# A change to a kernel

A Trainium2 kernel in Tile. Each change is traced through the code before it is run; then its result is given, and at the end why.

## The inputs

From the reference program:

~~~python
D_MODEL = 1024
BATCH = 1
SEQ = 512
DEPTH = 1
PLE_DIM = 256
POOL_WIDTH = D_MODEL // 2
POOL_GROUPS = 4
POOL_GROUP_DIM = POOL_WIDTH // POOL_GROUPS
POOL_WINDOWS = (2, 4, 8, 16)
SB_HEAD_DIM = 64
SB_HEADS = (D_MODEL // 2) // SB_HEAD_DIM
SB_WIDTH = SB_HEADS * SB_HEAD_DIM
Q_BLOCK = 128
N_BRANCHES = 2
OFF_Q = POOL_WIDTH
OFF_K = OFF_Q + SB_WIDTH
OFF_V = OFF_K + SB_WIDTH
OFF_GATE = OFF_V + SB_WIDTH
IN_WIDTH = OFF_GATE + N_BRANCHES * D_MODEL
N_GROUPS = 4
EXPERTS_PER_GROUP = 8
TOP_K_IN_GROUP = 2
D_EXPERT = D_MODEL // 2
LN_EPS = 1e-5
DEEPNORM_ALPHA = (2.0 * DEPTH) ** 0.25
DEEPNORM_BETA = (8.0 * DEPTH) ** -0.25
kernel_name = "hybrid_pool_stickbreak_hmoe_deepnorm"
_drawn_inputs = setup_inputs
def setup_inputs(seed: int = 0) -> dict:
    key = jax.random.key(seed)
    ks = jax.random.split(key, 24)
    L, D = DEPTH, D_MODEL
    def nrm(k, shape, scale):
        return jax.random.normal(k, shape, jnp.float32) * scale
    col_scale = jnp.concatenate([
        jnp.ones((POOL_WIDTH + 2 * SB_WIDTH,), jnp.float32),
        jnp.full((SB_WIDTH,), DEEPNORM_BETA, jnp.float32),
        jnp.ones((N_BRANCHES * D,), jnp.float32)])
    return {
        "x": nrm(ks[0], (BATCH, SEQ, D), 1.0),
        "p": nrm(ks[1], (DEPTH, BATCH, SEQ, PLE_DIM), 1.0),
        "w_in": nrm(ks[2], (L, D, IN_WIDTH), D ** -0.5) * col_scale,
        "w_pool": nrm(ks[3], (L, POOL_GROUPS, POOL_GROUP_DIM, POOL_GROUP_DIM), POOL_GROUP_DIM ** -0.5),
        "pool_scale": 1.0 + nrm(ks[4], (L, POOL_WIDTH), 0.1),
        "w_pu": nrm(ks[5], (L, POOL_WIDTH, D), DEEPNORM_BETA * POOL_WIDTH ** -0.5),
        "w_au": nrm(ks[6], (L, SB_WIDTH, D), DEEPNORM_BETA * SB_WIDTH ** -0.5),
        "w_o": nrm(ks[7], (L, D, D), DEEPNORM_BETA * D ** -0.5),
        "ln1_g": 1.0 + nrm(ks[8], (L, D), 0.02),
        "ln1_b": nrm(ks[9], (L, D), 0.02),
        "w_rg": nrm(ks[10], (L, D, N_GROUPS), D ** -0.5),
        "b_rg": nrm(ks[11], (L, N_GROUPS), 0.01),
        "w_re": nrm(ks[12], (L, N_GROUPS, D, EXPERTS_PER_GROUP), D ** -0.5),
        "b_re": nrm(ks[13], (L, N_GROUPS, EXPERTS_PER_GROUP), 0.01),
        "w_eg": nrm(ks[14], (L, N_GROUPS, EXPERTS_PER_GROUP, D, D_EXPERT), DEEPNORM_BETA * D ** -0.5),
        "w_eu": nrm(ks[15], (L, N_GROUPS, EXPERTS_PER_GROUP, D, D_EXPERT), DEEPNORM_BETA * D ** -0.5),
        "w_ed": nrm(ks[16], (L, N_GROUPS, EXPERTS_PER_GROUP, D_EXPERT, D), DEEPNORM_BETA * D_EXPERT ** -0.5),
        "w_pg": nrm(ks[17], (L, D, D), D ** -0.5),
        "w_pp": nrm(ks[18], (L, PLE_DIM, D), DEEPNORM_BETA * PLE_DIM ** -0.5),
        "ln2_g": 1.0 + nrm(ks[19], (L, D), 0.02),
        "ln2_b": nrm(ks[20], (L, D), 0.02),
    }
def setup_inputs(seed=0):
    import zlib
    import numpy as np
    out = dict(_drawn_inputs(seed))
    spreads = {}
    factors = {'pool_scale': 4.084,
     'ln1_g': 2.983,
     'ln1_b': 2.861,
     'b_rg': 29.469,
     'b_re': 23.484,
     'ln2_g': 8.039,
     'ln2_b': 8.368}
    for name, (base, spread) in spreads.items():
        noise = np.random.default_rng([zlib.crc32(name.encode()), seed]).standard_normal(out[name].shape)
        drawn = base * np.exp(spread * noise) if base else spread * noise
        out[name] = jnp.asarray(drawn.astype(out[name].dtype))
    for name, factor in factors.items():
        out[name] = (out[name] * factor).astype(out[name].dtype)
    return out
~~~

## The kernel

This version passes the check below. Parts that the changes do not touch are left out, as marked.

~~~python
import math
from contextlib import ExitStack
import numpy as np
import concourse.bass as bass
import concourse.tile as tile
from concourse import mybir
from concourse.bass import ds
from concourse._compat import with_exitstack
F32 = mybir.dt.float32
F32R = mybir.dt.float32r
U32 = mybir.dt.uint32
I32 = mybir.dt.int32
AF = mybir.ActivationFunctionType
OP = mybir.AluOpType
AX = mybir.AxisListType
NOSYNC = mybir.DependencyInfo(mybir.DependencyClass.NoSync, mybir.DependencyReason.DATA)
S, D = 512, 1024
NT = S // 128
KD = D // 128
HEADS, DH = 8, 64
WINDOWS = (2, 4, 8, 16)
E, FE = 32, 512
LAG = 3
FIXED, BIG, CAP = 3, 13, 64
KINDS = ("pm" "pp" "qqq" "pppp" "m")
ALPHA = 2.0 ** 0.25
EPS = 1e-5
@with_exitstack
def layer_kernel(ctx: ExitStack, tc: tile.TileContext, x, p, w_in, w_pool, pool_scale, w_pu, w_au,
# ... lines 30 to 35 left out
    def rows_bcast(ap, n):
        return bass.AP(tensor=ap.tensor, offset=ap.offset, ap=[[0, 128], [1, n]])
    cst = ctx.enter_context(tc.tile_pool(name="cst", bufs=1))
    big = ctx.enter_context(tc.tile_pool(name="big", bufs=8, side="right"))
    ps = ctx.enter_context(tc.tile_pool(name="ps", bufs=1, space=bass.MemoryType.PSUM))
    def s8(shape, dt, name):
        return big.tile(shape, dt, name=name, tag="s8")
    def mm(name="mm"):
        return ps.tile([128, 512], F32, name=name, tag="mm", bufs=4)
    def zz(name="zz"):
        return ps.tile([128, 512], F32, name=name, tag="zz", bufs=2)
    def tt(name="tt"):
        return ps.tile([128, 512], F32, name=name, tag="tt", bufs=2)
    ident = cst.tile([128, 128], F32, name="ident")
    ones = cst.tile([128, 128], F32R, name="ones")
    strict = cst.tile([128, 128], F32R, name="strict")
    onef = ones.bitcast(F32)
    nc.vector.memset(onef, 1.0)
    nc.gpsimd.affine_select(ident, onef, pattern=[[1, 128]], compare_op=OP.is_equal, fill=0.0,
                            base=0, channel_multiplier=-1)
    nc.gpsimd.affine_select(strict, onef, pattern=[[1, 128]], compare_op=OP.is_gt, fill=0.0,
                            base=0, channel_multiplier=-1)
    iota_e = cst.tile([128, E], F32, name="iota_e")
    nc.gpsimd.iota(iota_e, pattern=[[1, E]], base=0, channel_multiplier=0,
                   allow_small_or_imprecise_dtypes=True)
    iota_c = cst.tile([128, CAP], F32, name="iota_c")
    nc.gpsimd.iota(iota_c, pattern=[[1, CAP]], base=1, channel_multiplier=0,
                   allow_small_or_imprecise_dtypes=True)
    ecol = cst.tile([128, 1], F32, name="ecol")
    nc.gpsimd.iota(ecol, pattern=[[0, 1]], base=0, channel_multiplier=1, allow_small_or_imprecise_dtypes=True)
    mhalf = cst.tile([128, 1], F32, name="mhalf")
    nc.vector.memset(mhalf, -0.5)
    rcnt = cst.tile([128, 16], F32, name="rcnt")
# ... lines 69 to 71 left out
    wst_cm = tc.tile_pool(name="wst", bufs=2, side="right")
    wst = wst_cm.__enter__()
    att_cm = tc.tile_pool(name="att", bufs=1)
# ... lines 75 to 87 left out
    def wload(i):
        if i < len(wlist):
            src, a, b = wlist[i]
            wraw[i] = wst.tile([128, a, b], F32, name="wraw")
            nc.sync.dma_start(wraw[i], src)
    def wparts(i):
        if i < len(wlist):
            _, a, b = wlist[i]
            if i < len(wlist) - 1:
                hi, lo = (wst.tile([128, a, b], F32R, name=n) for n in ("whi", "wlo"))
            else:
                hi, lo = (res.tile([128, a, b], F32R, name=n, tag="x1", bufs=4) for n in ("whi", "wlo"))
# ... lines 100 to 108 left out
    def wnext():
        i = wpos[0]
        wpos[0] += 1
        wload(i + 2)
        wparts(i + 1)
        return wsplit.pop(i)
    def mm3(o, lh, ll, rh, rl, start, stop):
        nc.tensor.matmul(o, lh, rh, start=start, stop=False)
        nc.tensor.matmul(o, lh, rl, start=False, stop=False)
        nc.tensor.matmul(o, ll, rh, start=False, stop=stop)
    def warm(n):
        o = tt("warm_ps")
        for _ in range(n):
            nc.tensor.matmul(o[:, :128], ident, ident, start=True, stop=True)
    xth = [s8([128, 4, S], F32R, f"xth{i}") for i in range(2)]
    xtl = [s8([128, 4, S], F32R, f"xtl{i}") for i in range(2)]
    xrs = [att.tile([128, 2, D], F32, name="xr", tag="at", bufs=2) for _ in range(2)]
    def turn_x(tb, halves=(0, 1)):
        xr = xrs[tb // 2][:, tb % 2]
        for h in halves:
            pt = tt("xT_ps")
            for k in range(4):
                nc.tensor.transpose(pt[:, k * 128:(k + 1) * 128],
                                    xr[:, (4 * h + k) * 128:(4 * h + k + 1) * 128], ident)
            dst = xth[h][:, :, tb * 128:(tb + 1) * 128]
            src = pt.rearrange("p (k t) -> p k t", k=4)
            nc.scalar.activation(dst, src, AF.Copy)
            nc.vector.tensor_sub(xtl[h][:, :, tb * 128:(tb + 1) * 128], src, dst.bitcast(F32))
    def proj_block(o, hi, lo, c):
        for k in range(KD):
            mm3(o, hi[:, k, c * 128:(c + 1) * 128], lo[:, k, c * 128:(c + 1) * 128],
                xth[k // 4][:, k % 4, :], xtl[k // 4][:, k % 4, :], k == 0, k == KD - 1)
    LOW, HIGH = slice(0, DH), slice(DH, 128)
    qhl, khh, klo = [None] * HEADS, [None] * HEADS, [None] * 4
    def qk_tile(name, tag):
        wide = tag in ("u", "s0", "s1")
        bufs = {"qk": 10, "u": 2, "pooled": 2}.get(tag, 1)
        t = att.tile([128, 16 + S if wide else S], F32R, name=name, tag=tag, bufs=bufs)
        return t[:, :S]
    def proj_qk(half):
        hi, lo = wnext()
# ... lines 150 to 160 left out
        hi, lo = wnext()
# ... lines 162 to 174 left out
    v = att.tile([128, NT, 512], F32, name="v")
# ... lines 176 to 178 left out
    def att_front(h, tb):
# ... lines 180 to 185 left out
        l = att.tile([128, S], F32, name="l", bufs=2)
        sp = att.tile([128, S], F32, name="sp", bufs=4)
# ... lines 188 to 201 left out
    def att_back(h, tb, a):
        n = (tb + 1) * 128
        hp = h // 2
        if tb == 0:
            at_t[h] = att.tile([128, NT, S], F32, name="at", bufs=2)
        pt = tt("aT_ps")
# ... lines 208 to 219 left out
        hi = att.tile([128, S], F32R, name="aoh", tag="qk", bufs=10)
        lo = att.tile([128, S], F32R, name="aol", tag="qk", bufs=10)
# ... lines 222 to 225 left out
    def proj_gates():
        for c2 in range(8):
            hi, lo = wnext()
            if c2 % 2 == 0:
                g = s8([128, 4, S], F32, "gate")
                gates.append(g)
            for c in range(2):
                o = mm()
                proj_block(o, hi, lo, c)
                nc.scalar.activation(g[:, (c2 % 2) * 2 + c], o, AF.Copy)
                yield
    poh, pol = [None] * 4, [None] * 4
    def pool_mix():
        wp = att.tile([128, 4, 128], F32, name="wp")
        nc.sync.dma_start(wp, w_pool[0].rearrange("g c d -> c g d"))
        psc = att.tile([128, 4], F32, name="psc")
        nc.sync.dma_start(psc, pool_scale[0].rearrange("(g c) -> c g", c=128))
        pooled = {}
        def window(g, u):
            w = WINDOWS[g]
            cur, step, n = u, 1, 0
            while step < w:
                nxt = att.tile([128, 16 + S], F32, name=f"s{n % 2}", bufs=1)
# ... lines 249 to 252 left out
            m = att.tile([128, S], F32, name="pooled", bufs=2)
# ... lines 254 to 258 left out
        def mix(g):
            o = mm()
            nc.tensor.matmul(o, wp[:, g], pooled[g], start=True, stop=True)
            hi = att.tile([128, S], F32R, name="poh", bufs=4)
            lo = att.tile([128, S], F32R, name="pol", bufs=4)
            nc.scalar.activation(hi, o, AF.Copy, scale=psc[:, g:g + 1])
            nc.vector.scalar_tensor_tensor(lo, o, psc[:, g:g + 1], hi.bitcast(F32), op0=OP.mult, op1=OP.subtract)
            poh[g], pol[g] = hi, lo
        for g in range(4):
# ... lines 268 to 271 left out
            u = att.tile([128, 16 + S], F32, name="u", bufs=2)
# ... lines 273 to 282 left out
        for _ in range(4):
# ... lines 284 to 289 left out
        for _ in range(3):
# ... lines 291 to 294 left out
    ov = [mm() for _ in range(NT)]
    def proj_v(tb, kk, parts, ks=range(4)):
        ts = slice(tb * 128, (tb + 1) * 128)
        for k in ks:
            mm3(ov[tb], xth[kk][:, k, ts], xtl[kk][:, k, ts], parts[0][:, k], parts[1][:, k],
                kk == 0 and k == 0, kk == 1 and k == 3)
    with tc.manual_schedule():
        wraw[0] = wst.tile([128, 4, 512], F32, name="wraw")
        first = [wst.tile([128, 4, 512], F32R, name=n) for n in ("whi", "wlo")]
# ... lines 304 to 307 left out
        for tb in range(1, NT):
# ... lines 309 to 313 left out
        for k, eng in zip(range(4), (nc.vector, nc.gpsimd, nc.vector, nc.gpsimd)):
# ... lines 315 to 322 left out
        for tb in range(NT):
# ... lines 324 to 329 left out
        parts = wnext()
        for tb in range(NT):
            proj_v(tb, 1, parts)
            nc.scalar.activation(v[:, tb], ov[tb], AF.Copy)
    for _ in proj_qk(0):
# ... lines 335 to 346 left out
    for _ in f:
        pass
    merged = [s8([128, 2, KD, 128], F32R, "merged") for _ in range(NT)]
    for half in range(2):
        for br, (w, ah, al) in enumerate(((wpu, poh, pol), (wau, aoh, aol))):
            hi, lo = wnext()
            for c in range(4):
                g = gates[2 * br + half][:, c]
                sg = nc.scalar.activation(g, g, AF.Sigmoid)
                for le in last_exp[-8:]:
                    tc.add_manual_dep(sg.ins, le.ins.name, NOSYNC, reason="activation tables")
# ... lines 358 to 370 left out
    res = ctx.enter_context(tc.tile_pool(name="res", bufs=1))
    x1, acc = {}, {}
    def new_acc(b):
        t = res.tile([128, 2, D], F32, name="acc", bufs=2)
        for i in range(2):
            acc[b + i] = t[:, i]
    for b in (0, 2):
        new_acc(b)
    slp = ctx.enter_context(tc.tile_pool(name="slp", bufs=1))
    lnt_cm = tc.tile_pool(name="lnt", bufs=1)
    lnt = lnt_cm.__enter__()
    xtp_cm = tc.tile_pool(name="xtp", bufs=2)
    more_cm = tc.tile_pool(name="more", bufs=2, side="right")
    xtp = xtp_cm.__enter__()
    for tb in range(NT):
        nc.sync.dma_start(acc[tb], x2[tb * 128:(tb + 1) * 128])
    gb1 = s8([128, 2, D], F32, "gb1")
    gq, bq = (slp.tile([128, KD], F32, name=n) for n in ("gq", "bq"))
# ... lines 389 to 391 left out
    wrr = lnt.tile([128, KD, 36], F32, name="wrr")
# ... lines 393 to 395 left out
    rbias = lnt.tile([128, 36], F32, name="rbias")
    nc.sync.dma_start(rbias[:, :4], rows_bcast(b_rg, 4))
    nc.sync.dma_start(rbias[:, 4:], rows_bcast(b_re, E))
    gcol = lnt.tile([128, KD], F32, name="gcol")
    bcol = lnt.tile([128, KD], F32, name="bcol")
# ... lines 401 to 425 left out
    NU = len(units)
# ... lines 427 to 435 left out
    def expert(u, i):
        by_rank, r = [(g[0], g[1] + k) for g in units[u] for k in range(g[2])][i]
        if not by_rank:
            return r
        if (u, i) not in numbers:
            numbers[u, i] = nc.values_load(order[0:1, r:r + 1], engines=(mybir.EngineType.SP,), min_val=0, max_val=E - 1,
                                           skip_runtime_bounds_check_because="an expert's number")
        return numbers[u, i]
    def source(i):
        w, (u, n), ks = elist[i][:3]
        return w[ds(expert(u, n), 1)].rearrange("e p k f -> (e p) k f")[:, ks]
    FIRST = [(0, "s8"), (1, "s8"), (2, "s8"), (4, "wraw"), (5, "whi"), (6, "wlo"), (8, "wraw"), (9, "s8"), (10, "s8"),
# ... lines 448 to 451 left out
    def load_chunk(i, tag):
# ... lines 453 to 456 left out
        else:
            pool = more if tag == "more" else res if tag == "acc" else wst
            ew[i] = pool.tile([128, a, b], F32, name="ew", tag=tag, bufs=2)
# ... lines 460 to 465 left out
    def eload_first(n):
        while len(ew) < n:
            load_chunk(*FIRST[len(ew)])
    free, done, kept, keep = [], [0], [0], [0]
    def eload_past(n):
        while done[0] < n:
            tag = room_of[done[0]]
            done[0] += 1
            if tag == "s8" and kept[0] < keep[0]:
                kept[0] += 1
            elif tag != "acc":
                free.append(tag)
        while free and len(ew) < len(elist):
            load_chunk(sequence[len(ew)], free.pop(0))
    def give_back():
        free.extend(["s8"] * kept[0])
        kept[0] = keep[0] = 0
        eload_past(done[0])
    def norm_scale(pool, st):
        mv = pool.tile([128, 2], F32, name="mv", bufs=2)
        rs = pool.tile([128, 2], F32, name="rs", bufs=2)
        nc.vector.bn_aggr(mv, st)
        nc.vector.tensor_scalar(rs[:, :1], mv[:, 1:2], EPS, None, op0=OP.add)
        nc.gpsimd.tensor_tensor(rs[:, :1], rs[:, :1], mhalf, op=OP.pow)
        return rs, mv
    posm = cst.tile([128, NT, E], F32, name="posm")
    comb = cst.tile([128, NT, E], F32, name="comb")
    msk = cst.tile([128, NT, E], F32R, name="msk")
    ranked = {}
    order = cst.tile([128, E], I32, name="order")
    room = cst.tile([128, E], F32, name="room")
    x1T, lts = {}, {}
    def split_transpose(dst, src, between=None):
        for h in range(2):
            pt = tt("x1T_ps")
            for k in range(4):
                nc.tensor.transpose(pt[:, k * 128:(k + 1) * 128],
                                    src[:, (4 * h + k) * 128:(4 * h + k + 1) * 128], ident)
            pt = pt.rearrange("p (k t) -> p k t", k=4)
            nc.scalar.activation(dst[:, 0, 4 * h:4 * h + 4], pt, AF.Copy)
            nc.vector.tensor_sub(dst[:, 1, 4 * h:4 * h + 4], pt, dst[:, 0, 4 * h:4 * h + 4].bitcast(F32))
            if between and not h:
                between()
    def turn(tb, between=None):
        x1T[tb] = xtp.tile([128, 2, KD, 128], F32R, name="x1T")
        split_transpose(x1T[tb], acc[tb], between)
    def route(tb):
        lp = zz("lg_ps")
        for k in range(KD):
            if k == KD - 1:
                for kl in range(KD):
                    nc.tensor.matmul(lp[:36, :128], wr2[:, kl, :36], x1T[tb][:, 1, kl], start=False, stop=False)
            nc.tensor.matmul(lp[:72, :128], wr2[:, k], x1T[tb][:, 0, k], start=k == 0, stop=k == KD - 1)
        lt = (cst, lnt)[tb % 2].tile([72, 128], F32, name="lt")
        nc.scalar.activation(lt, lp[:72, :128], AF.Copy)
        lts[tb] = lt
    def fold_logits(o, tb):
        nc.tensor.matmul(o[:, tb % 2 * 40:tb % 2 * 40 + 40], lts[tb], fold[:72], start=True, stop=True)
    def t4(n, name, dt=F32):
        return lnt.tile([128, NT, n], dt, name=name)
    def bc(ap, shape):
        return ap.to_broadcast(shape)
    lg, gm, m8 = t4(40, "lg"), t4(8, "gm"), t4(8, "m8")
    sel = lnt.tile([128, NT, E], F32, name="sel", tag="wrr")
    oh = lnt.tile([128, 2, NT, E], F32, name="oh")
    oh1, oh2 = oh[:, 0], oh[:, 1]
    gi, i8, gif, e12, pen = t4(8, "gi", U32), t4(8, "i8", U32), t4(1, "gif"), t4(2, "e12"), t4(4, "pen")
    def choose(lp, b):
        n = slice(b, b + 2)
        nc.vector.tensor_add(lg[:, n], lp[:, :80].rearrange("p (b c) -> p b c", b=2), bc(lbias[:, None], [128, 2, 40]))
        for tb in range(b, b + 2):
            nc.vector.max(gm[:, tb], lg[:, tb, :8])
        for tb in range(b, b + 2):
            nc.vector.max_index(gi[:, tb], gm[:, tb], lg[:, tb, :8])
        nc.vector.tensor_copy(gif[:, n], gi[:, n, :1])
        nc.vector.tensor_tensor(pen[:, n], bc(iota_e[:, None, :4], [128, 2, 4]), bc(gif[:, n], [128, 2, 4]),
                                op=OP.not_equal)
        nc.vector.scalar_tensor_tensor(sel[:, n].rearrange("p b (g e) -> p b g e", g=4),
                                       bc(pen[:, n, :, None], [128, 2, 4, 8]), -1.0e30,
                                       lg[:, n, 8:].rearrange("p b (g e) -> p b g e", g=4), op0=OP.mult, op1=OP.add)
        for tb in range(b, b + 2):
            nc.vector.max(m8[:, tb], sel[:, tb])
        for tb in range(b, b + 2):
            nc.vector.max_index(i8[:, tb], m8[:, tb], sel[:, tb])
        nc.vector.tensor_copy(e12[:, n], i8[:, n, :2])
        io = bc(iota_e[:, None, :], [128, 2, E])
        nc.vector.tensor_tensor(oh1[:, n], io, bc(e12[:, n, :1], [128, 2, E]), op=OP.is_equal)
        nc.vector.tensor_tensor(oh2[:, n], io, bc(e12[:, n, 1:], [128, 2, E]), op=OP.is_equal)
        nc.vector.tensor_add(msk[:, n], oh1[:, n], oh2[:, n])
    def place(b):
        pp = zz("pos_ps")
        n = slice(b, b + 2)
        nc.tensor.matmul(pp[:, :2 * E], strict, msk[:, n].rearrange("p b e -> p (b e)"), start=True, stop=False)
        for tb in range(b):
            nc.tensor.matmul(pp[:, :2 * E], ones, bc(msk[:, tb:tb + 1], [128, 2, E]), start=False, stop=False)
        nc.tensor.matmul(pp[:, E:2 * E], ones, msk[:, b], start=False, stop=True)
        nc.vector.scalar_tensor_tensor(posm[:, n].rearrange("p b e -> p (b e)"), pp[:, :2 * E], 1.0,
                                       msk[:, n].rearrange("p b e -> p (b e)").bitcast(F32), op0=OP.add, op1=OP.mult)
    def count_tokens():
        ct = zz("ct_ps")
        for tb in range(NT):
            nc.tensor.matmul(ct[:, :E], ones, msk[:, tb], start=tb == 0, stop=tb == NT - 1)
        key, own = (lnt.tile([128, E], F32, name=n, tag=t) for n, t in (("key", "rbias"), ("own", "lbias")))
        kcol, rcol = (lnt.tile([128, 1], F32, name=n, tag=t) for n, t in (("kcol", "pen"), ("rcol", "e12")))
        nc.vector.scalar_tensor_tensor(key, ct[:, :E], float(E), iota_e, op0=OP.mult, op1=OP.subtract)
        nc.vector.tensor_scalar(key[:, :FIXED], key[:, :FIXED], -1.0e5, None, op0=OP.add)
        nc.vector.tensor_mul(own[:E], key[:E], ident[:E, :E])
        nc.vector.tensor_reduce(kcol[:E], own[:E], axis=AX.X, op=OP.add)
        nc.vector.tensor_scalar(own[:E], key[:E], kcol[:E], None, op0=OP.is_gt)
        nc.vector.tensor_reduce(rcol[:E], own[:E], axis=AX.X, op=OP.add)
        nc.vector.tensor_scalar(key[:E], iota_e[:E], rcol[:E], None, op0=OP.is_equal)
        return ct, key, rcol
    def rank(ct, at, rcol):
        o = zz("rk_ps")
        nc.tensor.matmul(o[:, :E], ecol[:E].to_broadcast([E, 128]), at[:E], start=True, stop=True)
        nc.tensor.matmul(o[:, E:2 * E], rcol[:E].to_broadcast([E, 128]), ident[:E, :E], start=True, stop=True)
        nc.vector.tensor_copy(order, o[:, :E])
        rk, over = (lnt.tile([128, E], F32, name=n, tag=t) for n, t in (("rk", "fold"), ("over", "i8")))
        nc.vector.tensor_copy(rk, o[:, E:2 * E])
        nc.vector.tensor_scalar(room, rk, BIG - 0.5, float(CAP // 2), op0=OP.is_lt, op1=OP.mult)
        nc.vector.tensor_scalar(over, rk, E - FIXED - 0.5, float(CAP // 2), op0=OP.is_gt, op1=OP.mult)
        nc.vector.scalar_tensor_tensor(room, room, float(CAP // 2), over, op0=OP.add, op1=OP.add)
        nc.vector.tensor_sub(over, ct[:, :E], room)
        countf = lnt.tile([128, 1], F32, name="countf")
        nc.vector.tensor_reduce(countf, over, axis=AX.X, op=OP.max)
        nc.vector.tensor_scalar(countf, countf, 0.0, None, op0=OP.max)
        nc.vector.tensor_copy(count, countf)
        return rk
    def weigh():
        dd, sp = (lnt.tile([128, NT, 5], F32, name=n, tag=t) for n, t in (("dd", "gi"), ("sgp", "stats")))
        sm, rc, gp = t4(5, "sgm"), t4(4, "rc"), t4(1, "gp")
        nc.vector.tensor_sub(dd[:, :, :4], lg[:, :, :4], bc(gm[:, :, :1], [128, NT, 4]))
        nc.vector.tensor_sub(dd[:, :, 4:], m8[:, :, 0:1], m8[:, :, 1:2])
        nc.scalar.activation(sp, dd, AF.Sigmoid)
        nc.scalar.activation(sm, dd, AF.Sigmoid, scale=-1.0)
        nc.vector.reciprocal(rc, sm[:, :, :4])
        nc.vector.tensor_mul(rc, sp[:, :, :4], rc)
        nc.vector.tensor_reduce(gp.rearrange("p b o -> p (b o)"), rc, axis=AX.X, op=OP.add)
        nc.vector.reciprocal(gp, gp)
        w2 = lnt.tile([128, 2, NT, 1], F32, name="w2")
        nc.vector.tensor_mul(w2[:, 0], sp[:, :, 4:], gp)
        nc.vector.tensor_mul(w2[:, 1], sm[:, :, 4:], gp)
        full = [128, 2, NT, E]
        t = lnt.tile(full, F32, name="by_two", tag="G")
        nc.vector.tensor_mul(t, oh, bc(w2, full))
        nc.vector.tensor_add(comb, t[:, 0], t[:, 1])
        return w2
    def relabel(rk, w2):
        full = [128, 2, NT, E]
        t, u = (lnt.tile(full, F32, name=n) for n in ("by_rank", "by_slot"))
        r2, s2 = (lnt.tile([128, 2, NT, 1], F32, name=n) for n in ("r2", "s2"))
        nc.vector.tensor_mul(t, oh, bc(rk[:, None, None, :], full))
        nc.vector.tensor_reduce(r2.rearrange("p i b o -> p (i b o)"), t.rearrange("p i b e -> p (i b) e"), axis=AX.X,
                                op=OP.add)
        nc.vector.tensor_mul(u, oh, bc(posm[:, None], full))
        nc.vector.tensor_reduce(s2.rearrange("p i b o -> p (i b o)"), u.rearrange("p i b e -> p (i b) e"), axis=AX.X,
                                op=OP.add)
        nc.vector.tensor_tensor(t, bc(iota_e[:, None, None, :], full), bc(r2, full), op=OP.is_equal)
        for x in (s2, w2):
            v = cst.tile([128, NT, E], F32, name="ranked", tag="lt" if x is w2 else "msk")
            nc.vector.tensor_mul(u, t, bc(x, full))
            nc.vector.tensor_add(v, u[:, 0], u[:, 1])
            ranked[x is w2] = v
    count = cst.tile([128, 1], I32, name="count")
    stats = lnt.tile([128, NT, 2, 6], F32, name="stats")
    def out_proj(tb, half, o, parts, ks=range(KD)):
        for k in ks:
            hi, lo = parts[k // 4]
            mm3(o[tb], merged[tb][:, 0, k], merged[tb][:, 1, k], hi[:, k % 4], lo[:, k % 4], k == 0, k == KD - 1)
    def residual(tb, half, o):
        cs = slice(half * 512, (half + 1) * 512)
        nc.vector.scalar_tensor_tensor(acc[tb][:, cs], acc[tb][:, cs], ALPHA, o[tb], op0=OP.mult, op1=OP.add)
        nc.vector.bn_stats(stats[:, tb, half], acc[tb][:, cs])
    scales = {}
    halves = (slice(0, 512), slice(512, 1024))
    def moments(tb):
        scales[tb] = norm_scale(lnt, stats[:, tb])
    def shift(tb):
        rs, mv = scales[tb]
        nc.vector.tensor_scalar(rs[:, 1:], mv[:, :1], rs[:, :1], -1.0, op0=OP.mult, op1=OP.mult)
    def normalise(tb):
        rs, _ = scales[tb]
        for cs in halves:
            nc.scalar.activation(acc[tb][:, cs], acc[tb][:, cs], AF.Identity, scale=rs[:, :1], bias=rs[:, 1:])
    def turned(t, h):
        return t.rearrange("p (k m) -> p m k", k=KD)[:, 64 * h:64 * h + 64]
    def keep_high(tb, hs=(0, 1)):
        if 0 in hs:
            x1[tb] = res.tile([128, 2, D], F32R, name="x1", bufs=4)
        for h in hs:
            nc.scalar.activation(turned(x1[tb][:, 0], h), acc[tb][:, halves[h]].rearrange("p (m k) -> p m k", k=KD), AF.Copy)
    def keep_low(tb, h, eng):
        eng.tensor_sub(turned(x1[tb][:, 1], h), acc[tb][:, halves[h]].rearrange("p (m k) -> p m k", k=KD),
                       turned(x1[tb][:, 0], h).bitcast(F32))
    o = [mm() for _ in range(NT)]
    parts = [wnext() for _ in range(2)]
    eload_first(3)
    for kk in range(2):
        for tb in range(NT):
            out_proj(tb, 0, o, parts, range(4 * kk, 4 * kk + 4))
    for tb in range(NT):
        residual(tb, 0, o)
    ob = tt("rb_ps")
    for k in range(KD):
        nc.tensor.matmul(ob[:, :36], bcol[:, k:k + 1].to_broadcast([128, 128]), wrr[:, k], start=k == 0,
                         stop=k == KD - 1)
    lbias = lnt.tile([128, 40], F32, name="lbias")
    nc.vector.memset(lbias, -3.0e38)
    nc.vector.tensor_add(lbias[:, :4], rbias[:, :4], ob[:, :4])
    nc.vector.tensor_add(lbias[:, 8:], rbias[:, 4:], ob[:, 4:36])
    nc.vector.tensor_mul(wrr, wrr, gcol[:, :, None].to_broadcast([128, KD, 36]))
    wr2 = lnt.tile([128, KD, 72], F32R, name="wr2")
    nc.scalar.activation(wr2[:, :, :36], wrr, AF.Copy)
    nc.vector.tensor_sub(wr2[:, :, 36:], wrr, wr2[:, :, :36].bitcast(F32))
    fold = lnt.tile([128, 40], F32, name="fold")
    nc.vector.memset(fold, 0.0)
    nc.vector.tensor_add(fold[:, :4], ident[:, :4], ident[:, 36:40])
    nc.vector.tensor_add(fold[:, 8:], ident[:, 4:36], ident[:, 40:72])
    o = [mm() for _ in range(NT)]
    parts = [wnext() for _ in range(2)]
    eload_first(7)
    xgs = {}
    def slots_and_weights(u):
        c = 0
        for by_rank, first, n, cap in units[u]:
            yield [t[:, :, first:first + n] for t in ((ranked[False], ranked[True]) if by_rank else (posm, comb))] + [
                n, cap, slice(c, c + n * cap)]
            c += n * cap
    def one_hots(G, us, b):
        for i, u in enumerate(us):
            for pos, _, n, cap, cs in slots_and_weights(u):
                shape = [128, 2, n, cap]
                nc.vector.tensor_tensor(G[:, :, i, cs].rearrange("p b (e c) -> p b e c", e=n),
                                        iota_c[:, None, None, :cap].to_broadcast(shape),
                                        pos[:, b:b + 2, :, None].to_broadcast(shape), op=OP.is_equal)
    def gather(G, o, kb, tbs):
        whole = len(tbs) == NT
        n = G[0].shape[2] * 128
        for kx in range(2):
            cs = slice((2 * kb + kx) * 128, (2 * kb + kx + 1) * 128)
            for tb in tbs:
                for i in range(2):
                    nc.tensor.matmul(o[:, kx * 256:kx * 256 + n], x1[tb][:, i, cs],
                                     G[tb // 2][:, tb % 2].rearrange("p u s -> p (u s)"),
                                     start=whole and tb == i == 0,
                                     stop=tb == NT - 1 and i == 1 and (whole or kx == 1))
    def open_bank(o):
        nc.tensor.matmul(o, strict[:, :1].to_broadcast([128, 128]), strict[:, None].to_broadcast([128, 4, 128]),
                         start=True, stop=False)
    def slots_of(us):
        for j in us:
            xgs[j] = slp.tile([128, KD, 128], F32, name="xg", bufs=2)
    def keep_slots(us, o, kb):
        o = o.rearrange("p (k e s) -> p k e s", k=2, e=2)
        for i in range(2):
            k = 2 * kb + i
            nc.scalar.activation(xgs[us[0]][:, k], o[:, i, 0], AF.Identity, scale=gq[:, k:k + 1], bias=bq[:, k:k + 1])
            if len(us) > 1:
                nc.vector.tensor_scalar(xgs[us[1]][:, k], o[:, i, 1], gq[:, k:k + 1], bq[:, k:k + 1], op0=OP.mult,
                                        op1=OP.add)
    def weights_of(j):
        if j < NU - 1:
            Gw = ex.tile([128, NT, 128], F32, name="Gw", tag="yh", bufs=2)
        else:
            Gw = outs[1][:, 0, :512].rearrange("p (b s) -> p b s", b=NT)
        for pos, com, n, cap, cs in slots_and_weights(j):
            shape = [128, NT, n, cap]
            G4 = Gw[:, :, cs].rearrange("p b (e c) -> p b e c", e=n)
            nc.vector.tensor_tensor(G4, iota_c[:, None, None, :cap].to_broadcast(shape),
                                    pos[:, :, :, None].to_broadcast(shape), op=OP.is_equal)
            nc.vector.tensor_mul(G4, G4, com[:, :, :, None].to_broadcast(shape))
        return Gw
    def turn_one_hots(Gw):
        o = tt("gt_ps")
        for tb in range(NT):
            nc.tensor.transpose(o[:, tb * 128:(tb + 1) * 128], Gw[:, tb], ident)
        Gt = slp.tile([128, S], F32R, name="Gt", bufs=1)
        ws = slp.tile([128, 1], F32, name="ws", bufs=1)
        nc.vector.tensor_scalar(Gt, o, 0.0, None, op0=OP.is_gt)
        nc.vector.tensor_reduce(ws, o, axis=AX.X, op=OP.add)
        return Gt, ws
    def renew(tb):
        if tb % 2 == 0:
            new_acc(tb)
        hi, lo = (x1[tb][:, i].rearrange("p (k m) -> p m k", k=KD).bitcast(F32) for i in range(2))
        nc.vector.tensor_add(acc[tb].rearrange("p (m k) -> p m k", k=KD), hi, lo)
        nc.vector.tensor_mul(acc[tb], acc[tb], gb1[:, 0])
        nc.vector.tensor_add(acc[tb], acc[tb], gb1[:, 1])
        nc.scalar.activation(acc[tb], acc[tb], AF.Copy, scale=ALPHA)
    def inner(j, n, o, ks):
        ne = n_experts[j]
        for k in ks:
            for i, cs in columns[j]:
                nc.tensor.matmul(o[cs], xgs[j][:, k, cs],
                                 ew[chunk0[j] + ne * (2 * n + k // 4) + i][:, k % 4], start=k == 0, stop=k == KD - 1)
            if k % 4 == 3:
                eload_past(chunk0[j] + ne * (2 * n + k // 4 + 1))
    with tc.manual_schedule():
        G = [lnt.tile([128, 2, 1, 128], F32R, name="G")]
# ... lines 765 to 777 left out
        shift(1)
        out_proj(2, 1, o, parts, range(0, 2))
        route(0)
        normalise(1)
        out_proj(2, 1, o, parts, range(2, 6))
        turn(1)
        keep_high(0)
        lg2 = zz("lg2_ps")
        fold_logits(lg2, 0)
        out_proj(2, 1, o, parts, range(6, 8))
        eload_first(10)
        residual(2, 1, o)
        moments(2)
        keep_low(0, 0, pool)
        keep_low(0, 1, dve)
        shift(2)
        out_proj(3, 1, o, parts, range(0, 2))
        route(1)
        normalise(2)
        out_proj(3, 1, o, parts, range(2, 3))
        fold_logits(lg2, 1)
        choose(lg2, 0)
        out_proj(3, 1, o, parts, range(3, 8))
        eload_first(13)
        residual(3, 1, o)
# ... lines 803 to 805 left out
        keep_high(1, (0,))
        shift(3)
        normalise(3)
        xs = [mm("xg_ps") for _ in range(4)]
        for o in xs:
            open_bank(o)
        route(2)
        keep_high(1, (1,))
        keep_low(1, 0, pool)
        keep_low(1, 1, dve)
        one_hots(G[0], (0,), 0)
        turn(3)
        keep_high(2)
        keep_low(2, 0, pool)
        route(3)
        xtp_cm.__exit__(None, None, None)
        more = more_cm.__enter__()
        eload_first(16)
        lg2 = zz("lg2_ps")
        fold_logits(lg2, 2)
        fold_logits(lg2, 3)
        for kb in range(2):
            gather(G, xs[kb], kb, (0, 1))
        keep_high(3)
        keep_low(2, 1, dve)
        choose(lg2, 2)
        keep_low(3, 0, pool)
        place(2)
        keep_low(3, 1, dve)
        eload_first(17)
        for kb in range(2, 4):
            gather(G, xs[kb], kb, (0, 1))
        G.append(lnt.tile([128, 2, 1, 128], F32R, name="G", tag="wr2"))
        one_hots(G[1], (0,), 2)
        counted = count_tokens()
        slots_of((0,))
        for kb in range(4):
            gather(G, xs[kb], kb, (2, 3))
            keep_slots((0,), xs[kb], kb)
            if kb == 1:
                first = mm()
                rk = rank(*counted)
            if kb:
                inner(0, 0, first, range(2 * kb - 2, 2 * kb))
        inner(0, 0, first, range(6, 8))
        relabel(rk, weigh())
    lnt_cm.__exit__(None, None, None)
    ex_cm = tc.tile_pool(name="ex", bufs=1)
    ex = ex_cm.__enter__()
    def pair(j, other, extra):
        last = j == NU - 1
        m = range(j + 1, min(j + 3, NU)) if j % 2 == 0 else None
        def embed(i):
            for _ in range(extra[i]):
                next(emb)
            keep[0] = KEEP.get((j, i), keep[0])
        h = ex.tile([128, FE], F32, name="h", bufs=1)
        four = n_experts[j] == 4
        def scatter():
            if other:
                next(other)
                next(other)
        for n in range(2):
            if j or n:
                o = mm()
                inner(j, n, o, range(KD // 2))
                embed(2 * n)
                if four:
                    scatter()
                inner(j, n, o, range(KD // 2, KD))
            else:
                o = first
            o, ht = o.rearrange("p (m f) -> p f m", f=4), h.rearrange("p (f m) -> p f m", f=4)
            if n == 0:
# ... lines 880 to 896 left out
        hT = ex.tile([128, 4, 128], F32, name="hT", tag="h", bufs=1)
# ... lines 898 to 903 left out
        if m:
            G = [ex.tile([128, 2, len(m), 128], F32R, name="G", tag="yl", bufs=2) for _ in range(2)]
# ... lines 906 to 913 left out
        embed(3)
        o = [mm(), mm()]
        if last:
            Gt, ws = turn_one_hots(Gw)
# ... lines 918 to 923 left out
        for f in range(4):
            for c in range(2):
                outer(j, hT, f, c, o[c])
            if f % 2:
                eload_past(chunk0[j] + n_experts[j] * (4 + (f + 1) // 2))
            if m and f % 2:
                og = [zz("xg_ps") for _ in range(2)]
                for i in range(2):
                    gather(G, og[i], f - 1 + i, range(NT))
                    keep_slots(m, og[i], f - 1 + i)
            if f == 1:
                embed(4)
                Gt, ws = turn_one_hots(Gw)
        embed(5)
        y = [weighted(o[c], ws) for c in range(2)]
        if j == 0:
            renew(2)
# ... lines 941 to 944 left out
    def outer(j, hT, f, c, o):
        ne = n_experts[j]
        for i, cs in columns[j]:
            nc.tensor.matmul(o[cs], hT[:, f, cs],
                             ew[chunk0[j] + ne * (4 + f // 2) + i][:, f % 2, halves[c]], start=f == 0, stop=f == 3)
    def weighted(o, ws):
        yh = ex.tile([128, 512], F32R, name="yh", bufs=2)
        yl = ex.tile([128, 512], F32R, name="yl", bufs=2)
        nc.scalar.activation(yh, o, AF.Copy, scale=ws)
        nc.vector.scalar_tensor_tensor(yl, o, ws, yh.bitcast(F32), op0=OP.mult, op1=OP.subtract)
        return yh, yl
    def split_acc(c):
        if c == 0:
            assert kept[0] >= 7
            outs.extend(s8([128, 2, D], F32, "outs") for _ in range(2))
            acc2["one"] = s8([128, 128], F32R, "one")
            nc.scalar.activation(acc2["one"], ident, AF.Copy)
            for n in ("acch", "accl"):
                acc2[n] = [s8([128, 2, D], F32R, n) for _ in range(2)]
        for tb in range(NT):
            h, l = (acc2[n][tb // 2][:, tb % 2, halves[c]] for n in ("acch", "accl"))
            nc.scalar.activation(h, acc[tb][:, halves[c]], AF.Copy)
            nc.gpsimd.tensor_sub(l, acc[tb][:, halves[c]], h.bitcast(F32))
            acc2[tb, c] = h, l
    acc2, outs = {}, []
    def scatter_steps(Gt, y):
        for c in range(2):
            cs = slice(c * 512, (c + 1) * 512)
            for tb in range(NT):
                o = (zz, mm)[tb > 1]("sc_ps")
                for i in range(2):
                    nc.tensor.matmul(o, Gt[:, tb * 128:(tb + 1) * 128], y[c][i], start=i == 0, stop=i == 1)
                nc.vector.tensor_add(acc[tb][:, cs], acc[tb][:, cs], o)
                yield
    def embedding():
        def load(q):
            cs = slice(q * 256, (q + 1) * 256)
            raw = s8([128, KD, 256], F32, "pgr"), ex.tile([128, 2, 256], F32, name="ppr", bufs=1)
            for r, w in zip(raw, (wpg, wpp)):
                nc.sync.dma_start(r, w[:, :, cs])
            return raw
        def rows(b):
            xf = s8([128, 2, D], F32, "xf")
            for i in range(2):
                nc.gpsimd.tensor_add(xf[:, i], x1[b + i][:, 0].bitcast(F32), x1[b + i][:, 1].bitcast(F32))
            return [xf[:, i] for i in range(2)]
        def turn_x1(xt, src):
            for h in range(2):
                pt = tt("x1T_ps")
                t = ex.tile([128, 4, 128], F32, name="x1t", tag="pph", bufs=1)
# ... lines 995 to 1006 left out
        nc.sync.dma_start(pr, p[0, 0].rearrange("(b t) c -> t b c", t=128))
        xf = rows(0)
        yield
        assert kept[0] >= 4
        pT = s8([128, 2, 2, S], F32R, "pT")
        for c in range(2):
            pt = tt("pT_ps")
            for tb in range(NT):
                nc.tensor.transpose(pt[:, tb * 128:(tb + 1) * 128], pr[:, tb, c * 128:(c + 1) * 128], ident)
            nc.scalar.activation(pT[:, 0, c], pt, AF.Copy)
            nc.vector.tensor_sub(pT[:, 1, c], pt, pT[:, 0, c].bitcast(F32))
        raw = load(0)
        yield
        xT = []
        for tb in range(NT):
            assert kept[0] >= (5, 6, 6, 7)[tb]
            if tb == 0:
                xf += rows(2)
            xt = s8([128, 2, KD, 128], F32R, "xT")
            xT.append(xt)
# ... lines 1027 to 1031 left out
        def split(raw):
            hi = s8([128, KD, 256], F32R, "pgh"), ex.tile([128, 2, 256], F32R, name="pph", bufs=1)
            lo = s8([128, KD, 256], F32R, "pgl"), ex.tile([128, 2, 256], F32R, name="ppl", bufs=1)
            for r, h, l in zip(raw, hi, lo):
                nc.scalar.activation(h, r, AF.Copy)
                nc.gpsimd.tensor_sub(l, r, h.bitcast(F32))
            return hi, lo
        yield
        assert kept[0] == 8
        for q in range(4):
            cs = slice(q * 256, (q + 1) * 256)
            (gh, ph), (gl, pl) = split(raw)
            if q < 3:
                raw = load(q + 1)
            yield
            for tb in range(NT):
                ts = slice(tb * 128, (tb + 1) * 128)
                o = zz("pg_ps")
                for k in range(KD):
                    mm3(o[:, :256], xT[tb][:, 0, k], xT[tb][:, 1, k], gh[:, k], gl[:, k], k == 0, k == KD - 1)
                for k in range(2):
                    mm3(o[:, 256:], pT[:, 0, k, ts], pT[:, 1, k, ts], ph[:, k], pl[:, k], k == 0, k == 1)
                sg = ex.tile([128, 256], F32, name="sg", bufs=1)
                nc.scalar.activation(sg, o[:, :256], AF.Sigmoid)
                nc.vector.tensor_mul(sg, o[:, 256:], sg)
                nc.gpsimd.tensor_add(acc[tb][:, cs], acc[tb][:, cs], sg)
                yield
    OWN = (512, 512, 640, 832)
    moments2 = {}
    def spread(tb, src):
        st = moments2[tb] = slp.tile([128, 2, 6], F32, name="st", bufs=2)
        for h in range(2):
            nc.vector.bn_stats(st[:, h], src[h])
    def scale_of(tb):
        moments2[tb] = norm_scale(slp, moments2[tb])
    def second_norm(tb, src, between=None):
        rs, mv = moments2[tb]
        o = outs[tb // 2][:, tb % 2]
        n = OWN[tb]
        lo, mid, hi = slice(0, 512), slice(512, n), slice(n, D)
        nc.vector.scalar_tensor_tensor(o[:, lo], src[0], mv[:, :1], gb[:, 0, lo], op0=OP.subtract, op1=OP.mult)
        if between:
            between()
        nc.scalar.activation(rs[:, 1:], rs[:, :1], AF.Copy, scale=-1.0)
        nc.scalar.activation(rs[:, 1:], mv[:, :1], AF.Copy, scale=rs[:, 1:])
        nc.scalar.activation(o[:, 512:], src[1], AF.Identity, scale=rs[:, :1], bias=rs[:, 1:])
        nc.gpsimd.tensor_mul(o[:, hi], o[:, hi], gb[:, 0, hi])
        nc.vector.scalar_tensor_tensor(o[:, lo], o[:, lo], rs[:, :1], gb[:, 1, lo], op0=OP.mult, op1=OP.add)
        nc.sync.dma_start(out2[tb * 128:(tb + 1) * 128, lo], o[:, lo])
        nc.gpsimd.tensor_add(o[:, hi], o[:, hi], gb[:, 1, hi])
        if n > 512:
            nc.vector.tensor_mul(o[:, mid], o[:, mid], gb[:, 0, mid])
            nc.vector.tensor_add(o[:, mid], o[:, mid], gb[:, 1, mid])
        nc.sync.dma_start(out2[tb * 128:(tb + 1) * 128, 512:], o[:, 512:])
    EMB = {3: (0, 0, 0, 1, 0, 0), 4: (1, 1, 1, 1, 1, 1), 5: (2, 2, 1, 2, 2, 1), 6: (2, 2, 1, 2, 1, 1)}
    KEEP = {(2, 5): 2, (3, 1): 4, (3, 5): 5, (4, 0): 6, (4, 1): 7, (4, 2): 8}
    with tc.manual_schedule():
        emb = embedding()
        other = None
        for j in range(NU):
            if j == NU - 2:
                keep[0] = 8
            elif j == max(EMB) + 1:
                for _ in emb:
                    assert False
                give_back()
            y = pair(j, other, EMB.get(j, (0,) * 6))
            other = scatter_steps(*y)
        gb = s8([128, 2, D], F32, "gb")
# ... lines 1101 to 1104 left out
        def keep_sum(tb):
            for c in (1, 0):
                nc.scalar.activation(acc[tb][:, halves[c]], total[tb][c], AF.Copy)
        for tb in range(NT):
            total.append([bank("sum_ps") for bank in ((zz, zz), (tt, tt), (mm, mm), (mm, mm))[tb]])
            for c in range(2):
                for i in range(2):
                    nc.tensor.matmul(total[tb][c], acc2["one"], acc2[tb, c][i], start=i == 0, stop=False)
            for c in range(2):
                for i in range(2):
                    nc.tensor.matmul(total[tb][c], Gt[:, tb * 128:(tb + 1) * 128], y[c][i], start=False, stop=i == 1)
            spread(tb, total[tb])
            if tb:
# ... lines 1118 to 1127 left out
    with tc.If(most > 0):
        with tc.tile_pool(name="ovf", bufs=1) as ov:
            x1T2 = ov.tile([128, KD, S], F32, name="x1T2")
            for tb in range(NT):
                t = ov.tile([128, D], F32, name="x1f")
# ... lines 1133 to 1141 left out
            wov = ov.tile([128, NT, E], F32, name="wov")
            nc.vector.tensor_tensor(wov, posm, room[:, None].to_broadcast([128, NT, E]), op=OP.is_gt)
            nc.vector.tensor_mul(wov, wov, comb)
            with tc.For_i(0, E, 1) as e:
                wc = ov.tile([128, NT], F32, name="wc")
                nc.vector.tensor_copy(wc, wov[:, :, ds(e, 1)].rearrange("p b e -> p (b e)"))
                wge = ov.tile([128, KD, FE], F32, name="wge")
                wue = ov.tile([128, KD, FE], F32, name="wue")
                wde = ov.tile([128, 4, D], F32, name="wde")
                for t, w in ((wge, weg), (wue, weu), (wde, wed)):
                    nc.sync.dma_start(t, w[ds(e, 1)].rearrange("e p k f -> (e p) k f"))
                for tb in range(NT):
# ... lines 1154 to 1160 left out
                    hh = ov.tile([128, FE], F32, name="hh")
# ... lines 1162 to 1167 left out
                    hT = ov.tile([128, 4, 128], F32, name="ohT")
# ... lines 1169 to 1181 left out
_INS = ['x', 'p', 'w_in', 'w_pool', 'pool_scale', 'w_pu', 'w_au', 'w_o', 'ln1_g', 'ln1_b', 'w_rg', 'b_rg',
        'w_re', 'b_re', 'w_eg', 'w_eu', 'w_ed', 'w_pg', 'w_pp', 'ln2_g', 'ln2_b']
_OUTS = [((1, S, D), 'float32')]
def kernel(**inputs):
# ... lines 1186 to 1189 left out
    for name in _INS:
        a = np.ascontiguousarray(inputs[name])
        arrays[f"in_{name}_dram"] = a
        args.append(nc.dram_tensor(f"in_{name}_dram", a.shape, mybir.dt.from_np(a.dtype), kind="ExternalInput").ap())
    for i, (shape, dtype) in enumerate(_OUTS):
        dt = mybir.dt.from_np(np.dtype(dtype))
        args.append(nc.dram_tensor(f"out_{i}_dram", shape, dt, kind="ExternalOutput").ap())
# ... lines 1197 to 1201 left out
~~~

## The check

Each version is built for the chip and then run in the instruction-level simulator with its race detector on. The run must end, and the outputs must be finite and agree with the reference within bounds. A version can fail by a data race, a semaphore race, a deadlock, NaN or inf, wrong values, a read of memory that it has not written, or a refusal by the build. The simulator fills memory that was never written with NaN and refuses most reads of bytes that still belong to an earlier tile. Tile gives a tile its slot at its first write; tiles of one tag take their slots in the order in which the code first writes them, while other ready work may be reordered; a deadlock over slots is found when the kernel is built. The race detector takes semaphore waits and drains, with what follows from them, as order. Queue order serves between TensorE's matmuls and transposes, except in the row-tile case below; on another engine it does not order a compute instruction's write after an earlier compute instruction's read, whatever the distance. It also counts as data races, when nothing orders them, two engines on one PSUM bank and 32-partition quadrant, reads included; two matmuls from different row tiles of one tiling mode into one bank and quadrant; and two Pool instructions in which different Q7 cores both read or both write the same 16 partitions, the cores being counted from each operand's start partition. A wait on an engine's compute instruction covers its earlier compute instructions. Most reads of SBUF or PSUM bytes last written under another tensor's name are refused, padding included.

## Change 1, to the kernel above

~~~diff
--- before.py
+++ after.py
@@ -698,20 +698,34 @@
                 nc.vector.tensor_tensor(G[:, :, i, cs].rearrange("p b (e c) -> p b e c", e=n),
                                         iota_c[:, None, None, :cap].to_broadcast(shape),
                                         pos[:, b:b + 2, :, None].to_broadcast(shape), op=OP.is_equal)
-    def gather(G, o, kb, tbs):
-        whole = len(tbs) == NT
+    def gather(G, o, kb):
         n = G[0].shape[2] * 128
         for kx in range(2):
             cs = slice((2 * kb + kx) * 128, (2 * kb + kx + 1) * 128)
-            for tb in tbs:
+            for tb in range(NT):
                 for i in range(2):
                     nc.tensor.matmul(o[:, kx * 256:kx * 256 + n], x1[tb][:, i, cs],
                                      G[tb // 2][:, tb % 2].rearrange("p u s -> p (u s)"),
-                                     start=whole and tb == i == 0,
-                                     stop=tb == NT - 1 and i == 1 and (whole or kx == 1))
-    def open_bank(o):
-        nc.tensor.matmul(o, strict[:, :1].to_broadcast([128, 128]), strict[:, None].to_broadcast([128, 4, 128]),
-                         start=True, stop=False)
+                                     start=tb == i == 0, stop=tb == NT - 1 and i == 1)
+    def gather_rows(G, o, c, tbs):
+        for tb in tbs:
+            for i in range(2):
+                nc.tensor.matmul(o[c], G[tb // 2][:, tb % 2, 0], x1[tb][:, i, halves[c]], start=tb == i == 0,
+                                 stop=tb == NT - 1 and i == 1)
+    def turn_rows(rows, h):
+        pt = tt("xgT_ps")
+        for k in range(4):
+            nc.tensor.transpose(pt[:, k * 128:(k + 1) * 128], rows[:, (4 * h + k) * 128:(4 * h + k + 1) * 128], ident)
+        for i in range(4):
+            k = 4 * h + i
+            src, g, b = pt[:, i * 128:(i + 1) * 128], gq[:, k:k + 1], bq[:, k:k + 1]
+            if i % 2:
+                nc.vector.tensor_scalar(xgs[0][:, k], src, g, b, op0=OP.mult, op1=OP.add)
+            else:
+                nc.scalar.activation(xgs[0][:, k], src, AF.Identity, scale=g, bias=b)
+    def busy(n):
+        for _ in range(n):
+            nc.tensor.matmul(spare, strict, strict[:, None].to_broadcast([128, 4, 128]), start=True, stop=True)
     def slots_of(us):
         for j in us:
             xgs[j] = slp.tile([128, KD, 128], F32, name="xg", bufs=2)
@@ -806,17 +820,19 @@
         keep_high(1, (0,))
         shift(3)
         normalise(3)
-        xs = [mm("xg_ps") for _ in range(4)]
-        for o in xs:
-            open_bank(o)
+        spare = mm("spare_ps")
+        xs = [mm("xg_ps") for _ in range(2)]
+        busy(4)
         route(2)
         keep_high(1, (1,))
         keep_low(1, 0, pool)
         keep_low(1, 1, dve)
         one_hots(G[0], (0,), 0)
+        busy(4)
         turn(3)
         keep_high(2)
         keep_low(2, 0, pool)
+        busy(5)
         route(3)
         xtp_cm.__exit__(None, None, None)
         more = more_cm.__enter__()
@@ -824,30 +840,33 @@
         lg2 = zz("lg2_ps")
         fold_logits(lg2, 2)
         fold_logits(lg2, 3)
-        for kb in range(2):
-            gather(G, xs[kb], kb, (0, 1))
         keep_high(3)
-        keep_low(2, 1, dve)
+        keep_low(2, 1, pool)
+        for c in range(2):
+            gather_rows(G, xs, c, (0, 1))
         choose(lg2, 2)
         keep_low(3, 0, pool)
+        keep_low(3, 1, pool)
+        busy(10)
         place(2)
-        keep_low(3, 1, dve)
         eload_first(17)
-        for kb in range(2, 4):
-            gather(G, xs[kb], kb, (0, 1))
         G.append(lnt.tile([128, 2, 1, 128], F32R, name="G", tag="wr2"))
         one_hots(G[1], (0,), 2)
         counted = count_tokens()
         slots_of((0,))
-        for kb in range(4):
-            gather(G, xs[kb], kb, (2, 3))
-            keep_slots((0,), xs[kb], kb)
-            if kb == 1:
-                first = mm()
-                rk = rank(*counted)
-            if kb:
-                inner(0, 0, first, range(2 * kb - 2, 2 * kb))
-        inner(0, 0, first, range(6, 8))
+        rows = lnt.tile([128, D], F32, name="rows")
+        busy(3)
+        for c in range(2):
+            gather_rows(G, xs, c, (2, 3))
+            if c:
+                nc.vector.tensor_copy(rows[:, halves[c]], xs[c])
+            else:
+                nc.scalar.activation(rows[:, halves[c]], xs[c], AF.Copy)
+        turn_rows(rows, 0)
+        rk = rank(*counted)
+        turn_rows(rows, 1)
+        first = mm()
+        inner(0, 0, first, range(KD))
         relabel(rk, weigh())
     lnt_cm.__exit__(None, None, None)
     ex_cm = tc.tile_pool(name="ex", bufs=1)
@@ -926,14 +945,19 @@
                 outer(j, hT, f, c, o[c])
             if f % 2:
                 eload_past(chunk0[j] + n_experts[j] * (4 + (f + 1) // 2))
-            if m and f % 2:
+            if m and j and f % 2:
                 og = [zz("xg_ps") for _ in range(2)]
                 for i in range(2):
-                    gather(G, og[i], f - 1 + i, range(NT))
+                    gather(G, og[i], f - 1 + i)
                     keep_slots(m, og[i], f - 1 + i)
             if f == 1:
                 embed(4)
                 Gt, ws = turn_one_hots(Gw)
+        if j == 0:
+            for kb in range(4):
+                og = zz("xg_ps")
+                gather(G, og, kb)
+                keep_slots(m, og, kb)
         embed(5)
         y = [weighted(o[c], ws) for c in range(2)]
         if j == 0:
@@ -1032,9 +1056,10 @@
         def split(raw):
             hi = s8([128, KD, 256], F32R, "pgh"), ex.tile([128, 2, 256], F32R, name="pph", bufs=1)
             lo = s8([128, KD, 256], F32R, "pgl"), ex.tile([128, 2, 256], F32R, name="ppl", bufs=1)
-            for r, h, l in zip(raw, hi, lo):
+            parts = [(t[0][:, :4], t[0][:, 4:], t[1]) for t in (raw, hi, lo)]
+            for r, h, l, eng in zip(*parts, (nc.gpsimd, nc.vector, nc.gpsimd)):
                 nc.scalar.activation(h, r, AF.Copy)
-                nc.gpsimd.tensor_sub(l, r, h.bitcast(F32))
+                eng.tensor_sub(l, r, h.bitcast(F32))
             return hi, lo
         yield
         assert kept[0] == 8
@@ -1083,8 +1108,8 @@
             nc.vector.tensor_mul(o[:, mid], o[:, mid], gb[:, 0, mid])
             nc.vector.tensor_add(o[:, mid], o[:, mid], gb[:, 1, mid])
         nc.sync.dma_start(out2[tb * 128:(tb + 1) * 128, 512:], o[:, 512:])
-    EMB = {3: (0, 0, 0, 1, 0, 0), 4: (1, 1, 1, 1, 1, 1), 5: (2, 2, 1, 2, 2, 1), 6: (2, 2, 1, 2, 1, 1)}
-    KEEP = {(2, 5): 2, (3, 1): 4, (3, 5): 5, (4, 0): 6, (4, 1): 7, (4, 2): 8}
+    EMB = {3: (1, 0, 0, 0, 0, 0), 4: (1, 1, 1, 1, 2, 0), 5: (2, 2, 1, 2, 2, 1), 6: (2, 2, 1, 2, 1, 1)}
+    KEEP = {(2, 2): 2, (3, 1): 4, (3, 3): 5, (3, 5): 6, (4, 0): 7, (4, 1): 8}
     with tc.manual_schedule():
         emb = embedding()
         other = None
~~~

### Trace

1. Hunks, in diff order.
 - `gather` loses `tbs` and always covers four token blocks. `open_bank` goes. `gather_rows`, `turn_rows` (tag "tt") and `busy` (the tile `spare`) arrive.
 - Second scheduled block: the four `xg_ps` banks become `spare` plus two `xs`. `keep_low(2,1)` and `keep_low(3,1)` move from dve to pool. A new `rows` tile is placed in `lnt`, and `rank` now sits between the two `turn_rows`.
 - `pair`: for j == 0 the next units' gathers move behind the f loop, one "zz" bank each.
 - `split`: three parts, with engines gpsimd, vector, gpsimd.
 - `EMB` and `KEEP`: new positions for the embedding steps and the kept s8 slots.

2. Layout: does the row form give the same `xgs[0]`? `keep_high` writes `turned(x1[tb][:, 0], h)`, so column k*128+m of x1 holds feature m*8+k. The old gather put `x1[:, i, k*128:(k+1)*128]` stationary, giving [m, slot] for k. The new one puts `G[tb // 2][:, tb % 2, 0]` ([128,128]) stationary and `x1[tb][:, i, halves[c]]` ([128,512]) moving, giving [slot, k*128+m] for k = 0..3 (c=0) and 4..7 (c=1). `turn_rows` transposes columns (4h+k)*128, giving [m, slot], and applies `gq[:, k:k+1]`, `bq[:, k:k+1]` with k = 4h+i. The index is the same. The one-hots are 0/1 and hi+lo are summed in fp32, so the values match.

3. Accumulation flags. `start=tb == i == 0` is true only at tb=0, i=0, in the first call. Trips: (0,0) start; (1,1) neither; (2,0) neither; (3,1) stop. `xs[0]` and `xs[1]` are separate tiles and banks, and `busy` writes only `spare`. The Trainium skill's PSUM page says a `first_mm` clears bits over its own bank's written quadrants only, so the groups held open across `choose`, `place` and `busy` keep their bits. The two-column-half `gather` starts kx=1 after kx=0 has finished accumulating, so clearing its bits costs nothing.

4. "mm" slots, four. Order of first writes: `spare`, `xs[0]`, `xs[1]`, `first`. They take over from `o[0..3]` of the second out-projection, each released by its `residual`. `residual(3, 1, o)` precedes all of them, and printed lines put no other "mm" between. In `pair(0)`, n=1 takes a fifth tile, for which `spare` is free after `busy(3)`. `spare` is never read, but only TensorE touches it. No cycle.

5. "zz" and "tt". The sequence lg2, pos_ps, ct_ps, rk_ps is unchanged: ct_ps lives until `rank` subtracts `room`, and rk_ps uses the other slot. `turn_rows` takes one "tt" each time, released by eight reads in all over two tiles. Do ACT and DVE collide in `pt`? `if i % 2` alternates engines on one bank. Tile orders same-bank pairs of different engines within one tensor, so each read waits for the other engine's last one. `rows[:, halves[0]]` is written by ACT and the other half by DVE, from different PSUM banks.

6. Who writes before the reads? `rows` half 0 is written before `turn_rows(rows, 0)`, half 1 before `turn_rows(rows, 1)`. `xgs[0][:, k]` has all eight k written before `inner(0, 0, first, range(KD))`. Its `eload_past` calls may reach `values_load(order...)`; `rank` stands before them, so `order` is written. `G[0]` is read before `by_two` takes tag "G" in `weigh`. The first `gather_rows` needs both halves of x1[0] and x1[1], and all those `keep_high`/`keep_low` calls precede it.

7. Space: `rows` is 4096 bytes. Printed `lnt` tags: wrr 1152, wr2 2304, oh 1024, G 1024, by_rank 1024, by_slot 1024, lg 640, lt 512, small ones about 1824; roughly 10528, with rows 14624. `ex`, at the same base with the same right-hand pools, holds h 2048, yh 4096, yl 4096, ppr/pph/ppl 6144, sg 1024 = 17408, which is larger and fits in the passing code.
 In full: big 65536, wst 49152, more 16384, res 49152, slp about 10592, cst about 4384, lnt 14624 = 209824, against about 208 KiB. Before `more` opens, xtp (2 × 8192) takes the same 16384. About 3 KiB remain. Hidden tiles could eat some, but `ex` already needs more than `lnt` now does.

8. Engines. `keep_low` on pool is SBUF only, as are all `split` operands. `zip(*parts, (...))` pairs three raw, three hi and three lo parts with three engines. DVE writes `lo[0][:, 4:]`, Pool writes `[:, :4]`: disjoint bytes. The local `rows` function in `embedding` is its own scope, so the new tile does not shadow it.

9. `pair(0)`: does deferring the gathers block? `m = range(1, 3)`. The "yl" slots hold both G tiles; the gathers precede `weighted`, which wants "yl" next. The second of `xgs[1]`, `xgs[2]` needs `xgs[0]`'s slot, read last by `inner(0, 1)`, earlier. Each `zz` is drained by `keep_slots`. The filling of G lies in left-out lines, unchanged.

10. Embedding count. Old nexts: 1+6+10+9 = 26. New: 1+6+10+9 = 26. The generator ends at the same point, so `assert False` is not reached.

11. Do the `kept` asserts hold? KINDS gives two experts for p and four for q (7·2+3·4+2·3 = 32), six chunks per expert. Count chunks done after (2,2): (3,0) at 8, (3,1) at 10, (3,3) at 14, (3,5) at 18, (4,0) at 22, (4,1) at 26, (4,2) at 30, (4,3) at 34, (4,4) at 38. The ring has 16 slots, eight of them s8.
 - Step 2 at (4,0) needs 4: twelve chunks since keep=4 with at most eight non-s8 slots; met.
 - Step 3 at (4,1) needs 5: keep=5 since 14, twelve chunks; met.
 - Step 4 at (4,2) needs 6: keep=6 since 18, twelve chunks; met.
 - Steps 6 and 7 at (4,4) need 7 and 8: keep=8 since 26, at most 12 outstanding, all done by 38; met.
 - Step 1 at (3,0) has keep=2 over eight chunks. Its assert, if any, and part of FIRST are left out; the printed tags interleave s8 with the others, so two are likely.

12. Slots at step 7: pT, four xT, raw, pgh, pgl make eight. The last xf is freed by step 6's transposes, issued just before. "pph" follows "x1t" in the same order as before.

13. No fault found. The riskiest new places are the early step at (3,0), resting on unseen tags, and the ACT/DVE reads of `pt`, closed by Tile's same-bank ordering. The forecast is that the version passes.

Verdict before the run: it passes the check (chance of passing: 80 in 100).

### Result

The version passed the check.

## Why change 1 passed

A near version read memory that it had not written, or went out of bounds:

~~~text
RuntimeError: Attempt to read data for sbuf tensor order_2362 (id: 233) accessed memory that's uninitialized
~~~

From that version to this one:

~~~diff
--- before.py
+++ after.py
@@ -864,9 +864,8 @@
                 nc.scalar.activation(rows[:, halves[c]], xs[c], AF.Copy)
         turn_rows(rows, 0)
+        rk = rank(*counted)
         turn_rows(rows, 1)
         first = mm()
-        inner(0, 0, first, range(0, 4))
-        rk = rank(*counted)
-        inner(0, 0, first, range(4, 8))
+        inner(0, 0, first, range(KD))
         relabel(rk, weigh())
     lnt_cm.__exit__(None, None, None)
~~~

The fragile point is the placement of `rk = rank(*counted)`. `rank` issues the only printed write of `order`: `nc.vector.tensor_copy(order, o[:, :E])`. The read is hidden in a helper. `inner` calls `eload_past(...)` when `k % 4 == 3`. With a freed slot this goes through `load_chunk` (partly left out), and `source` calls `expert`, whose by-rank branch issues `nc.values_load(order[0:1, r:r + 1], ...)`.

The near version ran `inner(0, 0, first, range(0, 4))` before `rank`, so its k = 3 trip reached `eload_past` while `order` had no writer. The message names exactly that tensor, `order_2362`, as uninitialized; that the first such load came from this trip is likely, since the message gives no instruction.

The passing version puts `rk = rank(*counted)` between the two `turn_rows` calls and only then runs `inner(0, 0, first, range(KD))`. Both trips that release chunks, k = 3 and k = 7, therefore follow the write. The kernel before the change was protected too: `rank` ran at `kb == 1`, ahead of `inner` over k = 0 and 1, and k = 3 came at `kb == 2`.

The deciding rule comes from the code and the message: in straight code, a dependency that Tile draws from its tile access history can order a read only after a write already issued. Nothing here makes the early read wait for a later `rank`.

On a chip. No chip run of this version is shown, and a pass in the simulator leaves that open.

The trace in hindsight. The forecast was right. Step 6 decided it: it follows `eload_past` to `values_load(order...)` and closes it with "`rank` stands before them", the very order whose reversal failed in the near version. Recounted sums agree: 14624 bytes for `lnt`, 17408 for `ex`, 209824 in total, 26 embedding steps before and after, and chunk positions 8 to 38. 

Step 11 guessed at `FIRST` and at a possible hidden assert for the early step at (3,0), and step 9 left the filling of `G` to unprinted lines. The pass settles both for the simulator, along with the space estimate of step 7. No second fault was named.

To carry over. When work that frees buffers is moved relative to a routing computation, follow its refill helper down to any register load of a computed index, and check that the tile holding the index is written earlier in the code than the first call that can reach that load.
